# A change to a kernel

A Trainium2 kernel in Tile. Each change is traced through the code before it is run; then its result is given, and at the end why.

## The inputs

From the reference program:

~~~python
D_MODEL = 1024
BATCH = 1
SEQ = 512
DEPTH = 1
PLE_DIM = 256
MIX_WIDTH = D_MODEL
ATTN_WIDTH = MIX_WIDTH // 2
SGU_WIDTH = MIX_WIDTH - ATTN_WIDTH
HEAD_DIM = 64
N_ATTN_HEADS = ATTN_WIDTH // HEAD_DIM
N_SGU_GROUPS = 4
SGU_GROUP_DIM = SGU_WIDTH // N_SGU_GROUPS
SGU_CHUNK = 128
DILATION_PAIRS = ((128, 1), (512, 4), (2048, 16))
QBLK = 128
D_FF = ((8 * D_MODEL + 3 * 256 - 1) // (3 * 256)) * 256
PROJ_COLS = 3 * ATTN_WIDTH + 2 * SGU_WIDTH
EPS = 1e-6
NEG = -1e30
DEPTH_2 = 2
N_MIXERS = 2
N_A_LAYERS = (DEPTH_2 + 1) // 2
N_B_LAYERS = DEPTH_2 // 2
Q_BLOCK = 128
SB_HEADS = 16
SB_HEAD_DIM = D_MODEL // SB_HEADS
DSA_HEADS = 16
DSA_LATENT = 128
DSA_V_DIM = D_MODEL // DSA_HEADS
IDX_HEADS = 8
IDX_DIM = 64
TOPK_MAX = 256
DSA_IN = DSA_HEADS * DSA_LATENT + DSA_LATENT + IDX_HEADS * IDX_DIM + IDX_DIM + IDX_HEADS
NUM_BUCKETS = 32
MAX_DISTANCE = 128
FFN_DIM = 2816
CONV_W = 3
RMS_EPS = 1e-6
NEG_2 = -1e30
_drawn_inputs = setup_inputs
def setup_inputs(seed=0):
    out = dict(first_inputs(seed))
    for name, value in second_inputs(seed + 1).items():
        if name != "x":
            out[name + "_2"] = value
    return out
def setup_inputs(seed=0):
    import zlib
    import numpy as np
    out = dict(_drawn_inputs(seed))
    spreads = {}
    factors = {'sgu_ln_g': 3.478,
     'sgu_ln_b': 6.822,
     'b_pe_gate': 8.0,
     'ada_b_2': 6.372,
     'norm_mix_2': 6.356,
     'norm_ffn_2': 4.896,
     'dsa_q_norm_2': 8.0,
     'dsa_k_norm_2': 8.0,
     'rel_bias_2': 5.067,
     'ffn_conv_b_2': 8.0}
    for name, (base, spread) in spreads.items():
        noise = np.random.default_rng([zlib.crc32(name.encode()), seed]).standard_normal(out[name].shape)
        drawn = base * np.exp(spread * noise) if base else spread * noise
        out[name] = __import__('jax').numpy.asarray(drawn.astype(out[name].dtype))
    for name, factor in factors.items():
        out[name] = (out[name] * factor).astype(out[name].dtype)
    return out
~~~

## The kernel

This version passes the check below. Parts that the changes do not touch are left out, as marked.

~~~python
import math
from contextlib import ExitStack
import concourse.bass as bass
import concourse.tile as tile
from concourse import mybir
F32 = mybir.dt.float32
F32R = mybir.dt.float32r
BF16 = mybir.dt.bfloat16
AF = mybir.ActivationFunctionType
ALU = mybir.AluOpType
PSUM = bass.MemoryType.PSUM
P = 128
S = 512
NB = S // P
D = 1024
KD = D // P
DFF = 2816
KF = DFF // P
EPS = 1e-6
NEG = -1e30
SENT = -3.0e38
TOPK = 128
AH, SBH, DH, IH = 8, 16, 16, 8
UNIT = 1024
BANKS = {"mm": 3, "sc": 2, "po": 1}
COLS = {}
# ... lines 27 to 36 left out
NCOLS = _n
def t5_buckets():
    out = []
    for n in range(S):
        if n < 16:
            out.append(n)
        else:
            v = 16 + int(math.log(n / 16) / math.log(128 / 16) * 16)
            out.append(min(v, 31))
    return out
class K:
    def __init__(self, tc, a, stop=99):
        self.tc, self.nc, self.a, self.stop = tc, tc.nc, a, stop
        self.n = 0
        self.turn = 0
    def t(self, pool, shape, dt=F32, tag="t", bufs=None):
        self.n += 1
        return pool.tile(list(shape), dt, name=f"{tag}_{self.n}", tag=tag, bufs=bufs)
    def unit(self, src, widths=(512, 512), eng=None):
        nc = self.nc
        n = sum(widths)
        raw = self.t(self.wp, [P, UNIT], F32, "raw", bufs=4)
        nc.sync.dma_start(raw[:, :n], src[:, :n])
        out, c = [], 0
        for w in widths:
            hi = self.t(self.wp, [P, 512], F32R, "whi", bufs=7)
            lo = self.t(self.wp, [P, 512], F32R, "wlo", bufs=7)
            nc.scalar.copy(hi[:, :w], raw[:, c:c + w])
            (eng or nc.vector).tensor_sub(lo[:, :w], raw[:, c:c + w], hi[:, :w].bitcast(F32))
            out.append((hi, lo))
            c += w
        return out
    def mm3(self, out, wh, wl, xh, xl, start, stop):
        mm = self.nc.tensor.matmul
        mm(out, wl, xh, start=start, stop=False)
        mm(out, wh, xh, start=False, stop=False)
        mm(out, wh, xl, start=False, stop=stop)
    def units(self, srcs):
        nc = self.nc
        raws, out = [], [[] for _ in srcs]
        for src in srcs:
            raws.append(self.t(self.wp, [P, UNIT], F32, "raw", bufs=4))
            nc.sync.dma_start(raws[-1], src)
        for j in range(2):
            for raw, o in zip(raws, out):
                hi = self.t(self.wp, [P, 512], F32R, "whi", bufs=7)
                lo = self.t(self.wp, [P, 512], F32R, "wlo", bufs=7)
                part = raw[:, j * 512:(j + 1) * 512]
                nc.scalar.copy(hi, part)
                nc.vector.tensor_sub(lo, part, hi.bitcast(F32))
                o.append((hi, lo))
        return out
    def slabs(self, pss, parts, xs, m=P, per=4, first=True, last=True):
        for k, (xh, xl) in enumerate(xs):
            s = slice(k % per * m, k % per * m + m)
            for ps, w in zip(pss, parts):
                hi, lo = w[k // per]
                self.mm3(ps, hi[:, s], lo[:, s], xh, xl, first and k == 0, last and k == len(xs) - 1)
    def tokmajor(self, pss, srcs, xs):
        w = []
        for k in range(KD):
            xh, xl = xs(k) if callable(xs) else xs[k]
            if k % 2 == 0:
                w = self.unit(srcs[k // 2])
            hi, lo = w[k % 2]
            for tb in range(NB):
                ts = slice(tb * P, (tb + 1) * P)
                self.mm3(pss[tb], xh[:, ts], xl[:, ts], hi, lo, k == 0, k == KD - 1)
    def bank(self, tag):
        return self.t(self.pp, [P, S], F32, tag, bufs=BANKS[tag])
    def any_ps(self):
        self.turn = (self.turn + 1) % 5
        return self.bank("sc" if self.turn > 2 else "mm")
    def mm_ps(self):
        return self.bank("mm")
    def sc_ps(self):
        return self.bank("sc")
    def tr_ps(self):
        return self.t(self.pp, [P, 2, S], F32, "tt", bufs=1)[:, 0, :]
    def four(self):
        return [self.bank("mm"), self.bank("mm"), self.bank("mm"), self.bank("po")]
    def add_square(self, acc, src, pool=None, tag="acc", eng=None):
        if acc is None:
            return self.square(src, self.t(pool or self.sp, [P, S], F32, tag, bufs=1))
        (eng or self.nc.gpsimd).tensor_add(acc, acc, self.square(src))
        return acc
    def square(self, src, out=None):
        sq = self.t(self.sp, [P, S], F32, "sq", bufs=2) if out is None else out
        self.nc.scalar.activation(sq, src, AF.Square)
        return sq
# ... lines 127 to 142 left out
    def stats(self, src, ones, out=None, bcast=True):
        nc = self.nc
        pc = self.tr_ps()
        for tb in range(NB):
            nc.tensor.matmul(pc[:, tb:tb + 1], src[:, tb * P:(tb + 1) * P], ones[:, 0:1], start=True, stop=True)
        ms = self.t(self.sp, [P, NB], F32, "ms", bufs=2)
        nc.vector.tensor_scalar(ms, pc[:, :NB], EPS, None, op0=ALU.add)
        rc = self.t(self.sp, [P, NB], F32, "rc", bufs=3)
        nc.gpsimd.tensor_tensor(rc, ms, self.mhalf[:, :NB], op=ALU.pow)
        if not bcast:
            return rc, None
        pb = self.tr_ps()
        for tb in range(NB):
            nc.tensor.matmul(pb[:, tb * P:(tb + 1) * P], rc[:, tb:tb + 1].to_broadcast([P, P]),
                             self.ident, start=True, stop=True)
        if out == "psum":
            return rc, pb
        if out == "bc":
            R = self.t(self.cp, [P, D], F32, "bc", bufs=1)[:, :S]
            nc.vector.tensor_copy(R, pb)
            return rc, R
        R = self.t(self.sp, [P, S], F32, "R", bufs=1) if out is None else out
        nc.vector.tensor_copy(R, pb)
        return rc, R
    def split(self, src, i, kind="h", pool=None):
        pool = pool or self.xp
        hi = self.t(pool, [P, S], F32R, f"{kind}h{i}", bufs=1)
        lo = self.t(pool, [P, S], F32R, f"{kind}l{i}", bufs=1)
        self.nc.scalar.copy(hi, src)
        self.nc.vector.tensor_sub(lo, src, hi.bitcast(F32))
        return hi, lo
    def split_scaled(self, src, col, i, kind="h", pool=None):
        pool = pool or self.xp
        hi = self.t(pool, [P, S], F32R, f"{kind}h{i}", bufs=1)
        lo = self.t(pool, [P, S], F32R, f"{kind}l{i}", bufs=1)
        self.nc.scalar.activation(hi, src, AF.Copy, scale=col)
        self.nc.vector.scalar_tensor_tensor(lo, src, col, hi.bitcast(F32), op0=ALU.mult, op1=ALU.subtract)
        return hi, lo
    def col(self, name, i=0):
        c = COLS[name] + i
        return self.consts[:, c:c + 1]
    def build(self):
        tc, nc, a = self.tc, self.nc, self.a
        with ExitStack() as ctx:
            cp = ctx.enter_context(tc.tile_pool(name="const", bufs=1))
            self.wp = ctx.enter_context(tc.tile_pool(name="w", bufs=1))
            self.xp = ctx.enter_context(tc.tile_pool(name="x", bufs=1))
            self.sp = ctx.enter_context(tc.tile_pool(name="small", bufs=1))
            self.dp = ctx.enter_context(tc.tile_pool(name="dram", bufs=1, space=bass.MemoryType.DRAM))
            self.pp = ctx.enter_context(tc.tile_pool(name="banks", bufs=1, space=PSUM))
            self.cp = cp
            X = [self.t(self.xp, [P, S], F32, f"X{k}") for k in range(KD)]
# ... lines 195 to 199 left out
            nc.gpsimd.affine_select(self.ident, self.ident, pattern=[[-1, P]], compare_op=ALU.not_equal,
                                    fill=1.0, base=0, channel_multiplier=1)
            self.ones1k = self.t(cp, [P, 1], F32, "ones1k")
            nc.vector.memset(self.ones1k, 1.0 / D)
            self.ones512 = self.t(cp, [P, 1], F32, "ones512")
            nc.vector.memset(self.ones512, 1.0 / 512)
            self.ones128 = self.t(cp, [P, 1], F32, "ones128")
            nc.vector.memset(self.ones128, 1.0 / 128)
# ... lines 208 to 214 left out
            self.c_row = self.dp.tile([1, D], F32, name="c_row", tag="c_row")
# ... lines 216 to 220 left out
            X, M, R = self.mixer_a(X)
# ... lines 222 to 239 left out
    def dump(self, X):
        for k in range(KD):
            self.nc.sync.dma_start(self.a["out"][:, k], X[k])
    def mixer_a(self, X):
        tc, nc, a = self.tc, self.nc, self.a
        xs = []
        def take(k):
            if k:
                nc.sync.dma_start(X[k], a["x"][:, k])
            xs.append(self.split_scaled(X[k], self.col("ln_pre_mix", k), k))
            return xs[k]
        with ExitStack() as ctx:
            mp = ctx.enter_context(tc.tile_pool(name="mixa", bufs=1))
            gctx = ctx.enter_context(ExitStack())
            pm2 = gctx.enter_context(tc.tile_pool(name="gate", bufs=1))
# ... lines 255 to 258 left out
            for k in range(KD):
                acc = self.add_square(acc, X[k])
            rc0, R0 = self.stats(acc, self.ones1k)
            pv = self.four()
            self.tokmajor(pv, [w0[8 + i] for i in range(4)], xs)
            V = []
# ... lines 265 to 269 left out
            nc.scalar.dma_start(wmT, a["wsT"])
            nc.gpsimd.affine_select(wmT, wmT, pattern=[[0, 4], [1, P]], compare_op=ALU.is_ge, fill=0.0,
                                    base=0, channel_multiplier=-1)
            bsr = self.t(pm2, [1, 512], F32, "bsr")
            nc.scalar.dma_start(bsr, a["b_spatial"])
            onesr = self.t(pm2, [1, P], F32, "onesr")
            nc.vector.memset(onesr, 1.0)
            lnb = self.t(pm2, [P, P], F32, "lnb")
            nc.scalar.dma_start(lnb, a["sgu_ln_b"].to_broadcast([P, P]))
            zt, mv = [], self.t(pm2, [P, 16, 2], F32, "mv")
            for tb in range(NB):
                z = self.t(pm2, [P, 512], F32, f"z{tb}")
                nc.scalar.activation(z, pz[tb], AF.Gelu_apprx_tanh, scale=rc0[:, tb:tb + 1])
                for g in range(4):
                    st = self.t(pm2, [P, 6], F32, "bnst", bufs=4)
                    nc.vector.bn_stats(st, z[:, g * P:(g + 1) * P])
                    nc.vector.bn_aggr(mv[:, tb * 4 + g, :], st)
                zt.append(z)
            lnr = self.t(pm2, [P, 16], F32, "lnr")
            nc.vector.tensor_scalar(lnr, mv[:, :, 1], EPS, None, op0=ALU.add)
            lnr2 = self.rsqrt(lnr, "lnr2", 1, pool=pm2)
            pr = self.sc_ps()
            for g in range(4):
                gs = slice(g * P, (g + 1) * P)
                nc.tensor.matmul(pr[:, gs], lnb, wmT[:, g, :], start=True, stop=False)
                nc.tensor.matmul(pr[:, gs], onesr, bsr[:, gs], start=False, stop=True)
            RB = self.t(pm2, [P, 4, P], F32, "RB")
            nc.scalar.copy(RB, pr.rearrange("p (g i) -> p g i", g=4))
            for tb in range(NB):
                for g in range(4):
                    gs, c = slice(g * P, (g + 1) * P), tb * 4 + g
                    nc.vector.tensor_scalar(zt[tb][:, gs], zt[tb][:, gs], mv[:, c, 0:1], lnr2[:, c:c + 1],
                                            op0=ALU.subtract, op1=ALU.mult)
            sacc, ms = None, [None] * 8
            for g in range(4):
                pu = self.mm_ps()
                self.slabs([pu], [self.unit(w0[4 + g])], xs)
                u = self.t(pm2, [P, S], F32, "u", bufs=2)
                nc.vector.tensor_mul(u, pu, R0)
                nc.scalar.activation(u, u, AF.Gelu_apprx_tanh)
                pmx = self.sc_ps()
                for tb in range(NB):
                    nc.tensor.matmul(pmx[:, tb * P:(tb + 1) * P], zt[tb][:, g * P:(g + 1) * P], wmT[:, g, :],
                                     start=True, stop=True)
                m = self.t(pm2, [P, S], F32, "m", bufs=2)
                nc.vector.scalar_tensor_tensor(m.rearrange("p (b i) -> p b i", b=NB),
                                               pmx.rearrange("p (b i) -> p b i", b=NB), self.col("sgu_ln_g"),
                                               RB[:, g:g + 1, :].to_broadcast([P, NB, P]), op0=ALU.mult, op1=ALU.add)
                nc.vector.tensor_mul(u, u, m)
                ms[4 + g] = self.split_scaled(u, self.col("sgu_out_norm", g), 4 + g, "m", mp)
                sacc = self.add_square(sacc, u, mp, "sacc")
            dist, base = self.dilated_bias(pm2, mp)
            gctx.close()
            at = ctx.enter_context(tc.tile_pool(name="atta", bufs=1))
            qz = self.padded(at)
            self.rel_bias(at)
            aacc, ks = [None], {}
            def project(i, j):
                ps = self.mm_ps()
                self.slabs([ps], [self.unit(w0[12 + 2 * i + j])], xs)
                if j == 0:
                    for h in range(2):
                        hs = slice(h * 64, h * 64 + 64)
                        nc.vector.scalar_tensor_tensor(qz[i % 2][hs, h, :], ps[hs], -0.125, R0[hs], op0=ALU.mult, op1=ALU.mult)
                else:
                    ks[i] = self.t(at, [P, S], F32, "k", bufs=2)
                    nc.vector.tensor_mul(ks[i], ps, R0)
            def weights(h):
                A = []
                Bt = self.t(at, [P, S], F32, "Bt", bufs=2)
                nc.vector.scalar_tensor_tensor(Bt, dist, 2.0 ** (-8.0 * (h + 1.0) / AH), base, op0=ALU.mult, op1=ALU.add)
                for qb in range(NB):
                    L = (qb + 1) * P
                    ps = self.sc_ps()
                    nc.tensor.matmul(ps[:, :L], qz[h // 2 % 2][:, h % 2, qb * P:(qb + 1) * P], ks[h // 2][:, :L], start=True, stop=True)
                    sb = self.t(at, [P, S], F32, "sb", bufs=2)
                    nm = self.t(at, [P, 1], F32, "nm", bufs=3)
                    nc.vector.tensor_tensor_reduce(sb[:, :L], ps[:, :L], Bt[:, S - L:], scale=1.0,
                                                   scalar=3.0e38, op0=ALU.add, op1=ALU.min, accum_out=nm)
                    A.append(self.softmax(at, sb, nm, L, -1.0))
                return A
            def apply(i, A):
                o = self.av(at, A, lambda kb, h: V[kb][:, (2 * i + h) * 64:(2 * i + h + 1) * 64], nc.scalar.copy)
                ms[i] = self.split_scaled(o, self.col("attn_out_norm", i), i, "m", mp)
                aacc[0] = self.add_square(aacc[0], o)
            todo = [(i, j) for i in range(4) for j in range(2)]
            for _ in range(4):
                project(*todo.pop(0))
            self.attend(AH // 2, weights, apply, lambda h: todo and project(*todo.pop(0)))
            aacc = aacc[0]
            Rs = self.t(mp, [P, S], F32, "Rs")
            self.stats(sacc, self.ones512, out=Rs)
            M, macc = [], None
            for n in range(8):
                ps = self.mm_ps()
                self.slabs([ps], [self.unit(a["w_out"][n][:, 512:], (512,))], ms[4:])
                m = self.t(self.xp, [P, S], F32, f"hh{n}", bufs=1)
                nc.vector.tensor_mul(m, ps, Rs)
                M.append(m)
            Ra = self.t(mp, [P, S], F32, "Rs")
            self.stats(aacc, self.ones512, out=Ra)
            for n in range(8):
                ps = self.mm_ps()
                self.slabs([ps], [self.unit(a["w_out"][n][:, :512], (512,))], ms[:4])
                m = self.t(at, [P, S], F32, "sb", bufs=2)
                nc.vector.tensor_mul(m, ps, Ra)
                nc.vector.tensor_add(M[n], M[n], m)
                macc = self.add_square(macc, M[n], eng=nc.vector if n == 7 else None)
                if n:
                    nc.scalar.mul(M[n - 1], M[n - 1], self.col("ln_post_mix", n - 1))
            nc.scalar.mul(M[7], M[7], self.col("ln_post_mix", 7))
        _, R = self.stats(macc, self.ones1k, out="bc")
        return X, M, R
    def attend(self, pairs, weights, apply, fill):
        A = [weights(0), weights(1)]
        for i in range(pairs):
            nxt = [weights(2 * i + 2), weights(2 * i + 3)] if i + 1 < pairs else None
            apply(i, A)
            A = nxt
            fill(2 * i)
            fill(2 * i + 1)
    def padded(self, pool):
        out = []
        for b in range(2):
            q = self.t(pool, [P, 2, S], F32, f"qz{b}")
            self.nc.gpsimd.memset(q[64:, 0, :], 0.0)
            self.nc.gpsimd.memset(q[:64, 1, :], 0.0)
            out.append(q)
        return out
    def post(self, X, M, R, k):
        self.nc.vector.tensor_mul(M[k], M[k], R)
        self.nc.vector.tensor_add(X[k], X[k], M[k])
    def dilated_bias(self, pool, keep):
        nc = self.nc
        dist = self.t(keep, [P, S], F32, "dist")
        nc.gpsimd.iota(dist, pattern=[[-1, S]], base=S - P, channel_multiplier=1, allow_small_or_imprecise_dtypes=True)
        cnt = self.t(pool, [P, S], F32, "cnt")
        nc.vector.memset(cnt, 0.0)
        nc.vector.tensor_scalar(cnt, dist, 128.0, None, op0=ALU.is_le)
        for r in (4, 16):
            eq = self.t(pool, [P, S], F32, "eq", bufs=1)
            di = self.t(pool, [P, S], mybir.dt.int32, "di", bufs=1)
            nc.gpsimd.iota(di, pattern=[[-1, S]], base=S, channel_multiplier=1)
            nc.vector.tensor_single_scalar(di, di, r - 1, op=ALU.bitwise_and)
            nc.vector.tensor_copy(eq, di)
            nc.vector.tensor_scalar(eq, eq, 0.0, None, op0=ALU.is_equal)
            nc.vector.tensor_add(cnt, cnt, eq)
        base = self.t(keep, [P, S], F32, "lbase")
        t2 = self.t(pool, [P, S], F32, "lt2")
        nc.vector.tensor_scalar(base, cnt, 0.0, 1e30, op0=ALU.is_equal, op1=ALU.mult)
        for c in (2, 3):
            nc.vector.tensor_scalar(t2, cnt, float(c), -math.log(c), op0=ALU.is_equal, op1=ALU.mult)
            nc.vector.tensor_add(base, base, t2)
        nc.gpsimd.affine_select(base, base, pattern=[[-1, S]], compare_op=ALU.is_ge, fill=1e30,
                                base=S - P, channel_multiplier=1)
        return dist, base
    def softmax(self, pool, sb, nm, L, sign):
        nc = self.nc
        e = self.t(pool, [P, L], F32, f"A{L}", bufs=4)
        den = self.t(pool, [P, 1], F32, "den", bufs=3)
        nc.scalar.activation(e, sb[:, :L], AF.Exp, bias=nm, scale=sign, accum_out=den)
        rd = self.t(pool, [P, 1], F32, "rd", bufs=2)
        nc.vector.reciprocal(rd, den)
        nc.vector.tensor_scalar(e, e, rd, None, op0=ALU.mult)
        return e
    def av(self, pool, A, V, copy):
        nc = self.nc
        out = self.bank("po")
        for kb in range(NB):
            n = S - kb * P
            pt = self.t(self.pp, [P, 2, S], F32, "tt", bufs=1)
            for h in range(2):
                for qb in range(kb, NB):
                    nc.tensor.transpose(pt[:, h, (qb - kb) * P:(qb - kb + 1) * P], A[h][qb][:, kb * P:(kb + 1) * P], self.ident)
            at = self.t(pool, [P, 2, S], F32, "AT", bufs=2)
            copy(at[:, :, :n], pt[:, :, :n])
            for h in range(2):
                nc.tensor.matmul(out[h * 64:h * 64 + 64, kb * P:], V(kb, h), at[:, h, :n], start=kb == 0, stop=kb == NB - 1)
        return out
    def ffn_a(self, X, M, R):
        tc, nc, a = self.tc, self.nc, self.a
        acc, xs = None, []
        with tc.tile_pool(name="ffn", bufs=1) as fp:
            ps = self.four()
            w = self.units([a["w_gate_up"][i] for i in range(4)])
            for k in range(KD):
                self.post(X, M, R, k)
                xs.append(self.split_scaled(X[k], self.col("ln_pre_ffn", k), k))
            self.slabs(ps, w, xs)
            for k in range(KD):
                acc = self.add_square(acc, X[k])
            _, R = self.stats(acc, self.ones1k)
            self.ada = self.ada_steps(0)
            hs = []
            for n in range(KF):
                if n > 1:
                    for j in range(2):
                        ps.append(self.any_ps())
                        self.slabs(ps[-1:], [self.unit(a["w_gate_up"][2 * n + j])], xs)
                        self.step()
                pg, pu = ps[:2]
                ps = ps[2:]
                g = self.t(fp, [P, S], F32, "g", bufs=2)
                nc.vector.tensor_mul(g, pg, R)
                nc.scalar.activation(g, g, AF.Silu)
                u = self.t(fp, [P, S], F32, "u", bufs=2)
                nc.vector.tensor_mul(u, pu, R)
                nc.gpsimd.tensor_mul(g, g, u)
                hs.append(self.split(g, n, "H", fp))
            es = []
            for k in range(2):
                e = self.t(self.sp, [P, S], F32, "sq", bufs=2)
                nc.scalar.dma_start(e, a["p"][:, k])
                hi = self.t(fp, [P, S], F32R, "g", bufs=2)
                lo = self.t(fp, [P, S], F32R, "u", bufs=2)
                nc.scalar.copy(hi, e)
                nc.vector.tensor_sub(lo, e, hi.bitcast(F32))
                es.append((hi, lo))
            M, macc = [], None
            for n in range(8):
                ps = self.down(a["w_down"][n], hs)
                m = self.t(self.xp, [P, S], F32, f"hh{n}", bufs=1)
                nc.scalar.copy(m, ps)
                M.append(m)
                macc = self.add_square(macc, m, eng=nc.vector if n == 7 else None)
                nc.scalar.mul(m, m, self.col("ln_post_ffn", n))
                self.step(2)
            _, R = self.stats(macc, self.ones1k, out="psum")
            E = []
            for n in range(8):
                if n % 4 == 0:
                    w = self.unit(a["w_pe_proj"][n // 4], (512, 512))
                ps = self.bank("sc" if n % 2 else "mm")
                hi, lo = w[n % 4 // 2]
                c = n % 2 * 256
                self.slabs([ps], [[(hi[:, c:], lo[:, c:])]], es)
                e = self.t(fp, [P, S], F32, f"Hh{n}", bufs=1)
                nc.scalar.copy(e, ps)
                E.append(e)
            ps = self.four()
            w = self.units([a["w_pe_gate"][i] for i in range(4)])
            xs = []
            for k in range(KD):
                self.post(X, M, R, k)
                xs.append(self.split(X[k], 8 + k, "H", fp))
            if self.stop == 2:
                return "stop"
            self.begin()
            for n in range(8):
                if n == 0:
                    self.slabs(ps, w, xs)
                elif n > 3:
                    ps = [self.mm_ps()]
                    self.slabs(ps, [self.unit(a["w_pe_gate"][n])], xs)
                g = self.t(fp, [P, S], F32, "g", bufs=2)
                nc.scalar.activation(g, ps.pop(0), AF.Sigmoid, bias=self.col("b_pe_gate", n))
                nc.vector.tensor_mul(g, g, E[n])
                nc.vector.tensor_add(X[n], X[n], g)
                self.finish(X, n, 0)
                self.step()
    def down(self, src, hs):
        ps = self.any_ps()
        w = self.unit(src[:, :1024]) + self.unit(src[:, 1024:2048]) + self.unit(src[:, 2048:], (512, 256))
        self.slabs([ps], [w], hs)
        return ps
    def broadcast_row(self, src):
        cb = self.t(self.cp, [P, D], F32, "bc", bufs=1)
        self.nc.sync.dma_start(cb, src)
        return cb
    def step(self, n=1):
        for _ in range(n):
            next(self.ada, None)
    def dots(self, jobs):
        nc, raw = self.nc, None
        for i, (src, row, out) in enumerate(jobs):
            raw = self.t(self.wp, [P, D], F32, "ada", bufs=1)
            nc.sync.dma_start(raw, src)
            yield
            nc.vector.tensor_tensor_reduce(raw, raw, row, scale=1.0, scalar=0.0, op0=ALU.mult, op1=ALU.add, accum_out=out)
    def ada_steps(self, l):
        nc, a = self.nc, self.a
# ... lines 551 to 555 left out
        for j, norm in enumerate(("norm_mix", "norm_ffn")):
            c = COLS[f"{norm}{l}"]
            nc.vector.scalar_tensor_tensor(self.A[2 * l + j], mod[:, 24 * j + 8:24 * j + 16], 1.0, self.consts[:, c:c + KD],
                                           op0=ALU.add, op1=ALU.mult)
        pt = self.tr_ps()
        nc.tensor.transpose(pt[:48, :P], mod, self.ident)
        rows = self.t(self.sp, [P, S], F32, "sq", bufs=2)[:48, :P]
        nc.scalar.copy(rows, pt[:48, :P])
        flat = self.dp.tile([48, P], F32, name=f"mods{l}", tag=f"mods{l}")
        nc.sync.dma_start(flat, rows)
# ... lines 566 to 569 left out
    def begin(self):
        self.acc, self.xd = None, []
    def finish(self, X, n, b):
        self.xd.append(self.split_scaled(X[n], self.A[b][:, n:n + 1], n))
        self.acc = self.add_square(self.acc, X[n])
    def residual(self, X, n, ps, l, gate, b):
        self.nc.vector.scalar_tensor_tensor(X[n], ps, self.mod[l][:, gate * 8 + n:gate * 8 + n + 1], X[n],
                                            op0=ALU.mult, op1=ALU.add)
        if b < 4:
            self.finish(X, n, b)
        else:
            self.nc.sync.dma_start(self.a["out"][:, n], X[n])
    def enter(self, X, b, ws):
        nc = self.nc
        pss = [self.bank("mm"), self.bank("mm"), self.bank("sc"), self.bank("po")]
        _, R = self.stats(self.acc, self.ones1k)
        self.slabs(pss, self.units(ws), self.xd)
        def slab(i, out=None):
            u = self.t(self.sp, [P, S], F32, "sq", bufs=2) if out is None else out
            nc.vector.tensor_mul(u, pss[i], R)
            nc.scalar.activation(u, u, AF.Identity, bias=self.bsh[b][:, i:i + 1])
            return u
        mod, sh = self.mod[b // 2], 24 * (b % 2)
        def operand(pool, tag):
            xs = []
            for k in range(KD):
                hi = self.t(self.xp, [P, S], F32R, f"hh{k}", bufs=1)
                lo = self.t(self.xp, [P, S], F32R, f"hl{k}", bufs=1)
                f = self.t(pool, [P, S], F32, tag(k), bufs=1)
                (nc.gpsimd if k % 4 else nc.vector).tensor_mul(f, X[k], R)
                nc.vector.tensor_scalar(f, f, self.A[b][:, k:k + 1], mod[:, sh + k:sh + k + 1], op0=ALU.mult, op1=ALU.add)
                nc.scalar.copy(hi, f)
                nc.vector.tensor_sub(lo, f, hi.bitcast(F32))
                xs.append((hi, lo))
            return xs
        return slab, operand
    def project(self, X, src, ms, l, gate, b):
        self.begin()
        for n in range(8):
            if n == 0:
                ps = [self.mm_ps() for _ in range(3)]
                self.slabs(ps, self.units([src[i] for i in range(3)]), ms)
            elif n > 2:
                ps = [self.mm_ps()]
                self.slabs(ps, [self.unit(src[n])], ms)
            self.residual(X, n, ps.pop(0), l, gate, b)
            self.step()
    def mixer_sb(self, X):
        tc, nc, a = self.tc, self.nc, self.a
        with tc.tile_pool(name="sb", bufs=1) as mp:
# ... lines 620 to 624 left out
            nc.vector.memset(dmask, 0.0)
            nc.gpsimd.affine_select(dmask, dmask, pattern=[[-1, P]], compare_op=ALU.is_gt, fill=NEG, base=0, channel_multiplier=1)
            dmaskb = self.t(mp, [P, P], BF16, "dmaskb")
            nc.vector.tensor_copy(dmaskb, dmask)
            zero = self.t(mp, [P, 1], F32, "zero")
            nc.vector.memset(zero, 0.0)
            V = [self.t(mp, [P, 1024], F32, f"v{tb}") for tb in range(NB)]
            qz, ks = self.padded(mp), {}
            def take(i, j, src):
                if j == 0:
                    for h in range(2):
                        hs = slice(h * 64, h * 64 + 64)
                        nc.scalar.mul(qz[i % 2][hs, h, :], src[hs], 0.125)
                else:
                    ks[i] = self.t(mp, [P, S], F32, "k", bufs=2)
                    nc.scalar.copy(ks[i], src)
# ... lines 641 to 644 left out
            def values(half):
                pv = [self.mm_ps(), self.mm_ps(), self.mm_ps(), self.sc_ps()]
                self.tokmajor(pv, [w[4 * half + i] for i in range(4)], xs)
                for tb in range(NB):
                    nc.scalar.copy(V[tb][:, half * 512:(half + 1) * 512], pv[tb])
            ms = []
            def weights(h):
                A = []
                for qb in range(NB):
                    L = (qb + 1) * P
                    ps = self.sc_ps()
                    nc.tensor.matmul(ps[:, :L], qz[h // 2 % 2][:, h % 2, qb * P:(qb + 1) * P], ks[h // 2][:, :L], start=True, stop=False)
                    nc.tensor.matmul(ps[:, L - P:L], identb, dmaskb, start=False, stop=True)
                    keep = self.t(mp, [P, S], F32, "keep", bufs=2)
                    nc.scalar.activation(keep[:, :L], ps[:, :L], AF.Sigmoid, scale=-1.0)
                    beta = self.t(mp, [P, L], F32, f"A{L}", bufs=4)
                    nc.scalar.activation(beta, ps[:, :L], AF.Sigmoid)
                    left = self.t(mp, [P, S], F32, "left", bufs=2)
                    nc.vector.tensor_tensor_scan(left[:, :L][:, ::-1], keep[:, :L][:, ::-1], zero.to_broadcast([P, L]), 1.0,
                                                 op0=ALU.mult, op1=ALU.add)
                    nc.gpsimd.tensor_mul(beta[:, :L - 1], beta[:, :L - 1], left[:, 1:L])
                    A.append(beta)
                return A
            def apply(i, A):
                o = self.av(mp, A, lambda kb, h: V[kb][:, (2 * i + h) * 64:(2 * i + h + 1) * 64], nc.vector.tensor_copy)
                ms.append(self.split(o, i, "m", mp))
            def fill(h):
                if h < 12:
                    i, j = h // 2 + 2, h % 2
                    pq = self.mm_ps()
                    self.slabs([pq], [self.unit(w[8 + 2 * i + j])], xs)
                    take(i, j, pq)
                if h == 5:
                    values(1)
# ... lines 679 to 683 left out
    def ffn_conv(self, X, l):
        tc, nc, a = self.tc, self.nc, self.a
        with tc.tile_pool(name="ffn", bufs=1) as fp:
# ... lines 687 to 717 left out
    def mixer_dsa(self, X):
        tc, nc, a = self.tc, self.nc, self.a
        with ExitStack() as ctx:
            Tw = self.Tw
            mp = ctx.enter_context(tc.tile_pool(name="dsa", bufs=1))
# ... lines 723 to 754 left out
            for qb in range(1, NB):
                L = (qb + 1) * P
                isc = self.t(mp, [P, L], F32, f"isc{qb}")
                for h in range(IH):
# ... lines 759 to 762 left out
                    if h == 0:
                        nc.vector.tensor_scalar(isc[:, :L], r[:, :L], wi[:, qb, 0:1], None, op0=ALU.mult)
                    else:
                        nc.vector.scalar_tensor_tensor(isc[:, :L], r[:, :L], wi[:, qb, h:h + 1], isc[:, :L],
                                                       op0=ALU.mult, op1=ALU.add)
                nc.gpsimd.affine_select(isc[:, L - P:L], isc[:, L - P:L], pattern=[[-1, P]], compare_op=ALU.is_ge,
                                        fill=NEG, base=0, channel_multiplier=1)
                work[qb] = isc
            def rounds(n):
                for _ in range(n):
                    for qb in range(1, NB):
                        L = (qb + 1) * P
                        m8 = self.t(mp, [P, 8], F32, "m8", bufs=8)
                        nc.vector.max(m8, work[qb][:, :L])
                        nc.vector.match_replace(work[qb][:, :L], m8, work[qb][:, :L], SENT)
# ... lines 778 to 780 left out
            def query(h, n):
                pq = self.mm_ps()
                self.slabs([pq], [self.unit(w[6 + h], eng=nc.gpsimd)], xs)
                q = self.t(mp, [P, S], F32, f"q{h}")
                nc.scalar.copy(q, pq)
                Q.append(q)
                rounds(n)
            def norms(h):
                pn = self.bank("po")
                sq = []
                for j in range(4):
                    sq.append(self.t(mp, [P, S], F32, "A512", bufs=4))
                    nc.scalar.activation(sq[j], Q[h - 3 + j], AF.Square)
                for j in range(4):
                    nc.tensor.matmul(pn[j * 32:(j + 1) * 32, :], ones32, sq[j], start=True, stop=True)
                rows = self.t(mp, [P, S], F32, "bm", bufs=2)
                nc.scalar.copy(rows, pn)
                pt = self.tr_ps()
                for qb in range(NB):
# ... lines 800 to 808 left out
            ll = self.t(mp, [P, S], F32R, "q15")
            nc.scalar.copy(lh, lat)
            nc.vector.tensor_sub(ll, lat, lh.bitcast(F32))
            wu = self.unit(a["dsa_w_uv"])
            V = [self.t(mp, [P, 1024], F32, f"v{tb}") for tb in range(NB)]
            for half in range(2):
                for tb in range(NB):
                    ts = slice(tb * P, (tb + 1) * P)
                    ps = self.mm_ps()
                    self.mm3(ps, lh[:, ts], ll[:, ts], wu[half][0], wu[half][1], True, True)
                    nc.scalar.copy(V[tb][:, half * 512:(half + 1) * 512], ps)
            for h in range(4, 8):
                query(h, 2)
            norms(7)
            pick = [None] * NB
            for qb in range(NB):
                L = (qb + 1) * P
                if qb == 0:
                    pk_ = self.t(mp, [P, L], F32, "pick0")
                    nc.vector.memset(pk_, 0.0)
                else:
                    pk_ = work[qb]
                    nc.vector.tensor_scalar(pk_[:, :L], work[qb][:, :L], SENT, NEG, op0=ALU.not_equal, op1=ALU.mult)
                nc.gpsimd.affine_select(pk_[:, L - P:L], pk_[:, L - P:L], pattern=[[-1, P]], compare_op=ALU.is_ge,
                                        fill=NEG, base=0, channel_multiplier=1)
                pick[qb] = pk_
            ms = []
            def weights(h):
                Th = self.t(mp, [P, S], F32, "Th", bufs=2)
                nc.sync.dma_start(Th, bass.AP(tensor=Tw.tensor, offset=Tw.offset + h * 1024, ap=[[1, P], [1, S]]))
                A = []
                for qb in range(NB):
                    L = (qb + 1) * P
                    ps = self.sc_ps()
                    nc.tensor.matmul(ps[:, :L], Q[h][:, qb * P:(qb + 1) * P], kn[:, :L], start=True, stop=True)
                    bm = self.t(mp, [P, S], F32, "bm", bufs=2)
                    nc.gpsimd.tensor_add(bm[:, :L], Th[:, :L][:, ::-1], pick[qb][:, :L])
                    sb = self.t(mp, [P, S], F32, "sb", bufs=2)
                    nc.vector.scalar_tensor_tensor(sb[:, :L], ps[:, :L], rq[h // 4][:, qb, h % 4:h % 4 + 1], bm[:, :L],
                                                   op0=ALU.mult, op1=ALU.add)
                    nm = self.t(mp, [P, 1], F32, "nm", bufs=4)
                    nc.vector.tensor_reduce(nm, sb[:, :L], axis=mybir.AxisListType.X, op=ALU.max, negate=True)
                    A.append(self.softmax(mp, sb, nm, L, 1.0))
                return A
            def apply(i, A):
                o = self.av(mp, A, lambda kb, h: V[kb][:, (2 * i + h) * 64:(2 * i + h + 1) * 64], nc.scalar.copy)
                hi = self.t(mp, [P, S], F32R, f"q{2 * i}")
                lo = self.t(mp, [P, S], F32R, f"q{2 * i + 1}")
                nc.scalar.copy(hi, o)
                nc.vector.tensor_sub(lo, o, hi.bitcast(F32))
                ms.append((hi, lo))
            def fill(h):
                if h < 8:
                    query(8 + h, 0)
                if h in (4, 8):
                    norms(h + 7)
            self.attend(DH // 2, weights, apply, fill)
            self.project(X, a["dsa_w_out"], ms, 1, 2, 3)
    def rel_bias(self, pool):
        nc, a = self.nc, self.a
        rb = self.t(self.cp, [DH, 32], F32, "rb")
        nc.gpsimd.dma_start(rb, a["rel_bias"])
        row = self.t(pool, [P, 2, S], F32, "AT", bufs=2).rearrange("p a b -> p (a b)")[:DH]
        b = t5_buckets()
        runs = []
        for x in range(1024):
            v = b[min(max(x - P + 1, 0), S - 1)]
            if runs and runs[-1][0] == v:
                runs[-1][2] = x + 1
            else:
                runs.append([v, x, x + 1])
        for v, x0, x1 in runs:
            nc.gpsimd.tensor_copy(row[:, x0:x1], rb[:, v:v + 1].to_broadcast([DH, x1 - x0]))
        self.Tw = self.dp.tile([DH, 1024], F32, name="Tw", tag="Tw")
        nc.gpsimd.dma_start(self.Tw, row)
def lay_out(i):
    import numpy as np
    def c(x):
        return np.ascontiguousarray(x)
    def fm(w):
        k, n = w.shape
        return c(w.reshape(k // P, P, n // P, P).transpose(2, 1, 0, 3).reshape(n // P, P, k))
    def tm(w):
        m = w.shape[1] // 512
        return c(w.reshape(4, 2, P, m, 512).transpose(3, 0, 2, 1, 4).reshape(4 * m, P, 1024))
    def pairs(a, b):
        return c(np.stack([fm(a), fm(b)], 1).reshape(-1, P, a.shape[0]))
    def cols(v):
        return v.reshape(-1, P).T
    i = {k: np.asarray(v) for k, v in i.items()}
    o = {}
    o["x"] = c(i["x"][0].T.reshape(KD, P, S).transpose(1, 0, 2))
    o["p"] = c(i["p"][0, 0].T.reshape(2, P, S).transpose(1, 0, 2))
    w = i["w_in"][0]
    o["w_in"] = c(np.concatenate([tm(w[:, 2048:]), fm(w[:, 1536:2048]), tm(w[:, 1024:1536]), pairs(w[:, :512], w[:, 512:1024])]))
    o["w_out"] = fm(i["w_out"][0])
    w = i["w_gate_up"][0]
    o["w_gate_up"] = pairs(w[:, :DFF], w[:, DFF:])
    o["w_down"] = fm(i["w_down"][0])
    o["w_pe_gate"] = fm(i["w_pe_gate"][0])
    o["w_pe_proj"] = c(fm(i["w_pe_proj"][0]).reshape(2, 4, P, 256).transpose(0, 2, 1, 3).reshape(2, P, UNIT))
    o["wsT"] = c(i["w_spatial"][0].transpose(2, 0, 1))
    o["b_spatial"] = c(i["b_spatial"][0].reshape(1, 512))
    o["sgu_ln_b"] = c(i["sgu_ln_b"][0].reshape(1, P))
    w = i["sb_w_in_2"][0]
    o["sb_w_in"] = c(np.concatenate([tm(w[:, 2048:]), pairs(w[:, :1024], w[:, 1024:2048])]))
    o["sb_w_out"] = fm(i["sb_w_out_2"][0])
    w = i["dsa_w_in_2"][0]
    last = w[:, 2688:2760].reshape(KD, P, 72).transpose(1, 0, 2).reshape(1, P, 576)
    last = np.concatenate([last, np.zeros((1, P, 448), np.float32)], 2)
    o["dsa_w_in"] = c(np.concatenate([fm(w[:, 2048:2176]), fm(w[:, 2176:2688]), last, fm(w[:, :2048])]))
    o["dsa_w_uv"] = c(i["dsa_w_uv_2"][0].transpose(1, 0, 2).reshape(P, 1024))
    o["dsa_w_out"] = fm(i["dsa_w_out_2"][0])
    o["rel_bias"] = c(i["rel_bias_2"].T)
    o["ffn_w_up"] = c(np.stack([pairs(w[:, :DFF], w[:, DFF:]) for w in i["ffn_w_up_2"]]))
    o["ffn_w_down"] = c(np.stack([fm(w) for w in i["ffn_w_down_2"]]))
    o["ada_w"] = c(i["ada_w_2"].transpose(0, 2, 1).reshape(2, 48, P, D))
    o["c"] = c(i["c_2"].reshape(1, D))
    sb, ds, up = i["sb_w_in_2"][0], i["dsa_w_in_2"][0], i["ffn_w_up_2"]
    first = []
    for l in range(2):
        if l == 0:
            first += [sb[:, x:x + P] for x in (0, 1024, P, 1024 + P)]
        else:
            first += [ds[:, 2048 + x:2048 + x + P] for x in (0, P, 2 * P, 3 * P)]
        first += [up[l][:, x:x + P] for x in (0, DFF, P, DFF + P)]
    o["w_first"] = c(np.stack([f.T for f in first]).reshape(4, 4, P, D))
    parts = {
        "norm_mix0": i["norm_mix_2"][0], "norm_mix1": i["norm_mix_2"][1],
# ... lines 938 to 940 left out
    }
    o["conv"] = c(np.concatenate([i["ffn_conv_w_2"], i["ffn_conv_b_2"][:, None]], 1).reshape(2, 4, 44, P).transpose(0, 3, 1, 2))
    o["consts"] = c(np.concatenate([cols(parts[n] if n in parts else i[n]) for n in COLS], 1))
    return o
def kernel(_stop=99, **inputs):
    import numpy as np
    import concourse.bacc as bacc
    from concourse.bass_utils import run_bass_kernel_spmd
    nc = bacc.Bacc("TRN2", target_bir_lowering=False, num_devices=1)
    arrays, args = {}, {}
    for name, v in lay_out(inputs).items():
        arrays[f"in_{name}"] = v
        args[name] = nc.dram_tensor(f"in_{name}", v.shape, mybir.dt.from_np(v.dtype), kind="ExternalInput").ap()
    args["out"] = nc.dram_tensor("out_x", (P, KD, S), F32, kind="ExternalOutput").ap()
# ... lines 955 to 957 left out
    got = r.results[0]["out_x"]
    return np.ascontiguousarray(got.transpose(1, 0, 2).reshape(1, D, S).transpose(0, 2, 1))
~~~

## The check

Each version is built for the chip and then run in the instruction-level simulator with its race detector on. The run must end, and the outputs must be finite and agree with the reference within bounds. A version can fail by a data race, a semaphore race, a deadlock, NaN or inf, wrong values, a read of memory that it has not written, or a refusal by the build. The simulator fills memory that was never written with NaN and refuses most reads of bytes that still belong to an earlier tile. Tile gives a tile its slot at its first write; tiles of one tag take their slots in the order in which the code first writes them, while other ready work may be reordered; a deadlock over slots is found when the kernel is built.

## Change 1, to the kernel above

~~~diff
--- before.py
+++ after.py
@@ -300,7 +300,7 @@
                     gs, c = slice(g * P, (g + 1) * P), tb * 4 + g
                     nc.vector.tensor_scalar(zt[tb][:, gs], zt[tb][:, gs], mv[:, c, 0:1], lnr2[:, c:c + 1],
                                             op0=ALU.subtract, op1=ALU.mult)
-            sacc, ms = None, [None] * 8
+            sacc, gated, ms = None, [], [None] * 8
             for g in range(4):
                 pu = self.mm_ps()
                 self.slabs([pu], [self.unit(w0[4 + g])], xs)
@@ -315,15 +315,15 @@
                 nc.vector.scalar_tensor_tensor(m.rearrange("p (b i) -> p b i", b=NB),
                                                pmx.rearrange("p (b i) -> p b i", b=NB), self.col("sgu_ln_g"),
                                                RB[:, g:g + 1, :].to_broadcast([P, NB, P]), op0=ALU.mult, op1=ALU.add)
-                nc.vector.tensor_mul(u, u, m)
-                ms[4 + g] = self.split_scaled(u, self.col("sgu_out_norm", g), 4 + g, "m", mp)
-                sacc = self.add_square(sacc, u, mp, "sacc")
+                gated.append(self.t(mp, [P, S], F32, f"ml{4 + g}", bufs=1))
+                nc.vector.tensor_mul(gated[g], u, m)
+                sacc = self.add_square(sacc, gated[g], mp, "sacc")
             dist, base = self.dilated_bias(pm2, mp)
             gctx.close()
             at = ctx.enter_context(tc.tile_pool(name="atta", bufs=1))
             qz = self.padded(at)
             self.rel_bias(at)
-            aacc, ks = [None], {}
+            aacc, ks, outs = [None], {}, []
             def project(i, j):
                 ps = self.mm_ps()
                 self.slabs([ps], [self.unit(w0[12 + 2 * i + j])], xs)
@@ -350,44 +350,50 @@
                 return A
             def apply(i, A):
                 o = self.av(at, A, lambda kb, h: V[kb][:, (2 * i + h) * 64:(2 * i + h + 1) * 64], nc.scalar.copy)
-                ms[i] = self.split_scaled(o, self.col("attn_out_norm", i), i, "m", mp)
+                outs.append(self.t(mp, [P, S], F32, f"ml{i}", bufs=1))
+                nc.scalar.copy(outs[i], o)
                 aacc[0] = self.add_square(aacc[0], o)
+                if i == 1:
+                    Rs = self.t(mp, [P, S], F32, "Rs")
+                    self.stats(sacc, self.ones512, out=Rs)
+                    for g in range(4):
+                        normed(gated[g], Rs, "sgu_out_norm", 4 + g, g)
+            def normed(src, R, gain, i, g):
+                f = self.t(self.sp, [P, S], F32, "sq", bufs=2)
+                nc.vector.scalar_tensor_tensor(f, src, self.col(gain, g), R, op0=ALU.mult, op1=ALU.mult)
+                ms[i] = self.split(f, i, "m", mp)
             todo = [(i, j) for i in range(4) for j in range(2)]
             for _ in range(4):
                 project(*todo.pop(0))
             self.attend(AH // 2, weights, apply, lambda h: todo and project(*todo.pop(0)))
-            aacc = aacc[0]
-            Rs = self.t(mp, [P, S], F32, "Rs")
-            self.stats(sacc, self.ones512, out=Rs)
+            Ra = self.t(mp, [P, S], F32, "Rs")
+            self.stats(aacc[0], self.ones512, out=Ra)
+            for i in range(4):
+                normed(outs[i], Ra, "attn_out_norm", i, i)
+            ms = ms[4:] + ms[:4]
             M, macc = [], None
+            ps = [self.any_ps() for _ in range(5)]
+            self.slabs(ps, self.units([a["w_out"][n] for n in range(5)]), ms)
             for n in range(8):
-                ps = self.mm_ps()
-                self.slabs([ps], [self.unit(a["w_out"][n][:, 512:], (512,))], ms[4:])
-                m = self.t(self.xp, [P, S], F32, f"hh{n}", bufs=1)
-                nc.vector.tensor_mul(m, ps, Rs)
-                M.append(m)
-            Ra = self.t(mp, [P, S], F32, "Rs")
-            self.stats(aacc, self.ones512, out=Ra)
-            for n in range(8):
-                ps = self.mm_ps()
-                self.slabs([ps], [self.unit(a["w_out"][n][:, :512], (512,))], ms[:4])
-                m = self.t(at, [P, S], F32, "sb", bufs=2)
-                nc.vector.tensor_mul(m, ps, Ra)
-                nc.vector.tensor_add(M[n], M[n], m)
-                macc = self.add_square(macc, M[n], eng=nc.vector if n == 7 else None)
-                if n:
-                    nc.scalar.mul(M[n - 1], M[n - 1], self.col("ln_post_mix", n - 1))
-            nc.scalar.mul(M[7], M[7], self.col("ln_post_mix", 7))
+                if n > 4:
+                    ps = [self.any_ps()]
+                    self.slabs(ps, [self.unit(a["w_out"][n])], ms)
+                p = ps.pop(0)
+                macc = self.add_square(macc, p, eng=nc.vector if n == 7 else None)
+                M.append(self.t(self.xp, [P, S], F32, f"hh{n}", bufs=1))
+                nc.scalar.mul(M[n], p, self.col("ln_post_mix", n))
         _, R = self.stats(macc, self.ones1k, out="bc")
         return X, M, R
     def attend(self, pairs, weights, apply, fill):
         A = [weights(0), weights(1)]
         for i in range(pairs):
-            nxt = [weights(2 * i + 2), weights(2 * i + 3)] if i + 1 < pairs else None
+            nxt = []
+            for h in range(2):
+                fill(2 * i + h)
+                if i + 1 < pairs:
+                    nxt.append(weights(2 * i + 2 + h))
             apply(i, A)
             A = nxt
-            fill(2 * i)
-            fill(2 * i + 1)
     def padded(self, pool):
         out = []
         for b in range(2):
@@ -488,11 +494,9 @@
             M, macc = [], None
             for n in range(8):
                 ps = self.down(a["w_down"][n], hs)
-                m = self.t(self.xp, [P, S], F32, f"hh{n}", bufs=1)
-                nc.scalar.copy(m, ps)
-                M.append(m)
-                macc = self.add_square(macc, m, eng=nc.vector if n == 7 else None)
-                nc.scalar.mul(m, m, self.col("ln_post_ffn", n))
+                macc = self.add_square(macc, ps, eng=nc.vector if n == 7 else None)
+                M.append(self.t(self.xp, [P, S], F32, f"hh{n}", bufs=1))
+                nc.scalar.mul(M[n], ps, self.col("ln_post_ffn", n))
                 self.step(2)
             _, R = self.stats(macc, self.ones1k, out="psum")
             E = []
@@ -901,7 +905,8 @@
     o["p"] = c(i["p"][0, 0].T.reshape(2, P, S).transpose(1, 0, 2))
     w = i["w_in"][0]
     o["w_in"] = c(np.concatenate([tm(w[:, 2048:]), fm(w[:, 1536:2048]), tm(w[:, 1024:1536]), pairs(w[:, :512], w[:, 512:1024])]))
-    o["w_out"] = fm(i["w_out"][0])
+    w = i["w_out"][0]
+    o["w_out"] = fm(np.concatenate([w[512:], w[:512]]))
     w = i["w_gate_up"][0]
     o["w_gate_up"] = pairs(w[:, :DFF], w[:, DFF:])
     o["w_down"] = fm(i["w_down"][0])
~~~

### Trace

1. Hunks in order.
- H1: adds the list `gated`.
- H2: `u*m` goes to a new tile, tag `ml{4+g}` in `mp`, bufs=1; the split is postponed.
- H3: adds the list `outs`.
- H4a: `apply` copies `o` (bank "po") to tag `ml{i}`; at i==1 it forms `Rs` and calls `normed` ("sq", `mh`/`ml` 4..7).
- H4b: `Ra`, four more `normed`, `ms` rotated, five banks from `any_ps`, `self.units` on five sources ("raw" bufs=4, "whi"/"wlo" bufs=7), `M[n]` in `hh{n}` read from PSUM.
- H4c: `attend` calls `fill` before each `weights`; this affects all three mixers.
- H5: `ffn_a` squares and scales `ps` directly.
- H6: rows of `w_out` swapped by halves.

2. Tags `ml4..7`. Does the split's `lo` wait on a tile it needs? `normed` reads `gated[g]` into `f` ("sq"). `split(f, i, "m", mp)` then writes `mh{i}` from `f` and `ml{i}` from `f` and `hi`. The readers of `gated[g]` are the Square in `add_square` and the `scalar_tensor_tensor` making `f`; neither needs `lo`. The slot frees before `lo` is written. The same holds for `outs[i]` in `ml0..3`. F32 and F32R are both 2048 bytes per partition, so no new space.

3. Tag "sq", bufs=2. `aacc[0]` comes from `add_square(None, o)` with tag "acc", so no "sq" tile is long-lived. At i=1 the order is the square of `o`, f0, f1, f2, f3; each is consumed by its own add or split. No cycle.

4. Tag "Rs", pool bufs=1. `Rs` is written at i==1 and read only by four `normed` calls in that apply. `Ra` is written after `attend` and takes the freed slot. `stats` uses "tt" (`pc`, then `pb`) after the `pt` tiles of `av` for pair 1, each of them released by its copy. `sacc` was finished in the g loop.

5. Operands. `normed`: three SBUF inputs, all from partition 0, on VectorE. `nc.scalar.copy(outs[i], o)`, the Square of `p` and `nc.scalar.mul(M[n], p, col)` are ScalarE reads of PSUM, which the Trainium skill's page "PSUM — Partial Sum Buffer" allows; GpSimd may not touch PSUM, and its `tensor_add(acc, acc, self.square(src))` sees only SBUF tiles. Both readers of each bank are on ScalarE, so no second engine reads it.

6. New `attend` in `mixer_a`. Prologue projects (0,0),(0,1),(1,0),(1,1). Trip i=0: fill(0) projects (2,0) into `qz[0]`, whose readers weights(0), (1) are already traced; weights(2) reads `qz[1]`, `ks[1]`; fill(1) makes `ks[2]` in the slot of `ks[0]` (bufs=2); weights(3). Trip i=1: (3,0) into `qz[1]` after weights(2), (3); weights(4) reads `qz[0]`, `ks[2]`; `ks[3]` replaces `ks[1]`. Trip i=2: `todo` empty, weights(6), (7) read `qz[1]`, `ks[3]`. Tags `A{L}` hold four tiles: two pairs. Every read has its writer.

7. New `attend` in the other mixers. `mixer_sb`: fill(h) targets pair `h // 2 + 2`, the pattern of step 6; `values(1)` at h=5 falls in trip 2, long before pair 4 reads columns 512 on. Its call to `attend` is left out. `mixer_dsa`: fill(h) appends Q[8+h]; norms(11) at h=4 follows query(11) at h=3; weights(8) comes in trip 3, weights(12) in trip 5, after norms(15) in trip 4. norms(11) asks for four "A512" tiles while heads 4, 5 hold two, and apply(2) is now traced after it. Is that a cycle? sq0, sq1 take the slots of heads 2, 3; their matmuls into `pn` free them for sq2, sq3. So `pn` ("po", bufs=1) completes and frees before apply(2) needs "po". The tail of `norms` is left out.

8. Values. Old: `M = W_sgu·(u·g)·Rs + W_attn·(o·g)·Ra`, with R per token. New: R is applied before the matmul, which commutes per column. `ms[4:] + ms[:4]` puts the SGU slabs at k=0..3, and `concatenate([w[512:], w[:512]])` puts the SGU rows first. `macc` squares the unscaled `p`, as before. H5 only drops a copy. The arithmetic agrees.

9. Banks. `any_ps` cycles `turn` mod 5: values 0, 1, 2 give "mm", 3, 4 give "sc". Five consecutive calls give 3 "mm" and 2 "sc", exactly `BANKS`. PSUM stays 3+2+1+2 = 8 banks.

10. `self.units` on five sources. Raw tiles r0..r4 are written in order; "raw" has 4 slots, so r4's DMA waits for one of r0..r3 to be released. Each raw is read in both passes: `for j in range(2): for raw, o in zip(raws, out)`. First-write order of "whi":
- #1..#5: r0..r4 at j=0
- #6..#10: r0..r4 at j=1

"wlo" has the same order. r0 is released only after `nc.scalar.copy(hi, part)` and `tensor_sub` for #6 have read it.

11. Can #6 run before #5? Tiles of one tag are first written in code order, so #6 follows #5. #5 is `nc.scalar.copy(hi, r4[:, 0:512])` and needs r4 loaded. r4 needs a slot. r0 waits on #6, r1 on #7, r2 on #8, r3 on #9, all after #5. All four raw slots are held by r0..r3, since they are first written before r4. The cycle: DMA r4 → release of r0 → #6 → #5 → DMA r4. No printed line reads a raw's second half earlier, so no schedule breaks it.

12. Count against the constants. With four sources, r0..r3 fit the 4 raw slots; the 8 "whi" tiles exceed 7 by one, and #8 takes the slot of #1, freed when `slabs` finishes k=0..3, which needs only j=0 tiles. That is why four works. With five, "whi" alone would also resolve: #8..#10 take slots of #1..#3 after k=3. The raw count, 5 live against `bufs=4`, is the binding one.

13. Rest of the loop. n=0..4 pop the five banks; n=5..7 use `self.unit` with two halves over 8 slabs (`k // per` = 0, 1). `hh{n}` replaces `xs` hi tiles whose last reader is project (3,1). In `ffn_a`, `hh{n}` is written after the last gate-up slab. The waits of the removed `mixer_a` blocks on `Rs` and `Ra` are now carried through `ms`.

14. Weighing. Steps 2 to 9 and 13 close. Steps 10 and 11 give a slot cycle between "raw" and "whi"/"wlo" that holds on every schedule and follows from printed lines alone. A deadlock over slots is found at build, ahead of any simulated fault, and the left-out parts of step 7 could only matter later. The forecast is a deadlock reported when the kernel is built.

Verdict before the run: it deadlocks (chance of passing: 3 in 100).

### Result

The version deadlocked.

~~~text
DeadlockException: Deadlock detected!
Tile ada_669_2458 (needed by I-2459, InstDMACopy from kernel.py::550) is waiting for a slot of tag 'ada' of pool 'w' (bufs=1); all of that tag's slots are held by ada_662_2420.
Tile raw_534_1809 (needed by I-1810, InstDMACopy from kernel.py::79) is waiting for a slot of tag 'raw' of pool 'w' (bufs=4); all of that tag's slots are held by raw_530_1801, raw_531_1803, raw_532_1805, raw_533_1807.
If the tiles on a line above must be live at the same time, raise bufs= for their tag or give some of them another tag.
  line 960, in kernel: with tile.TileContext(nc) as tc:
~~~

## Trying a fix

Steps 10 and 11 found this fault. The message's tile raw_534_1809 is their r4, the DMA of kernel.py::79, and holders raw_530 to raw_533 are r0 to r3. The "ada" line is likely downstream. A repair must stage at most four sources per `units` call.

~~~diff
--- before.py
+++ after.py
@@ -374,5 +374,6 @@
             M, macc = [], None
             ps = [self.any_ps() for _ in range(5)]
-            self.slabs(ps, self.units([a["w_out"][n] for n in range(5)]), ms)
+            self.slabs(ps[:4], self.units([a["w_out"][n] for n in range(4)]), ms)
+            self.slabs(ps[4:], [self.unit(a["w_out"][4])], ms)
             for n in range(8):
                 if n > 4:
~~~

Four raws now fit four slots, and the eighth "whi" tile needs only the first group's k=0..3. The fifth source uses `unit`, so its raw follows the release of r0 without a cycle, and all five banks stay. No space is added. The remaining risk is a fault the deadlock hid: the new `attend` order around left-out lines, or the shifted `turn` in ffn_conv. Those weigh little against a pass. Chance of passing: 84 in 100.

The patched version passed the check.

The run confirms that four sources per `units` call let the build finish and that the values agree; the patched version was not run on a chip. The patch cures the fault for the check and keeps the five banks. It gives up only the joint staging of the fifth source, whose products now come in a `slabs` call of their own. Staging at most four sources is one repair, not the only one as the text before the run has it: a fifth "raw" slot would also break this cycle, if the memory has room for it, which the printed lines do not settle. That the "ada" line was downstream is borne out, since `dots` was left alone.

## Why change 1 failed

The rule is that tiles of one tag are first written in code order, as the check states, while a slot returns only after its tile's last read. `units` gives every raw its last read in the second pass of `for j in range(2)`, behind a first-pass read of every source. Before the change, every call whose sources are printed passed three or four, no more than the raw slots (the lines that give `enter` its `ws` are left out), and the printed lines of `mixer_a` used only `unit`.

On a chip. The build stops while the instructions are being ordered, so no program exists and nothing reaches a chip.

The trace in hindsight. The forecast was right, by the right cause. Steps 10 and 11 decided it, and both hold. Step 12's account of four sources is borne out by the patched version. Step 7 rested on left-out lines (the `attend` call in `mixer_sb`, the tail of `norms`). The patched version keeps both places, which settles them for the simulator, along with the values of step 8. The trace named no second fault and did not foresee the "ada" line.

To carry over. When a change raises the number of sources given to a helper that loads all of them and then reads each in several passes, count the tiles live at once against that tag's `bufs`. Check whether the read that frees a slot is ordered after a write that needs the tile still waiting.
